# A change to a kernel

A Trainium2 kernel in raw Bass. Each change is traced through the code before it is run; then its result is given, and at the end why.

## The inputs

From the reference program:

~~~python
D_MODEL = 1024
BATCH = 1
SEQ = 512
DEPTH = 1
D_LRU = 1024
LRU_HEADS = 16
LRU_HEAD_DIM = D_LRU // LRU_HEADS
CONV_WIDTH = 4
LRU_C = 8.0
D_POOL = 512
POOL_WINDOWS = (2, 4, 8, 16)
POOL_GROUPS = len(POOL_WINDOWS)
POOL_GROUP_DIM = D_POOL // POOL_GROUPS
D_IN = 2 * D_LRU + D_POOL + 2 * D_MODEL
N_GROUPS = 4
EXPERTS_PER_GROUP = 8
N_EXPERTS = N_GROUPS * EXPERTS_PER_GROUP
TOP_K_EXPERT = 2
D_EXPERT = 512
EXPERT_BLOCK = 256
PLE_DIM = 256
EPS = 1e-6
kernel_name = "hybrid_rglru_pool_hmoe_ple"
_drawn_inputs = setup_inputs
def setup_inputs(seed: int = 0) -> dict:
    key = jax.random.key(seed)
    ks = jax.random.split(key, 32)
    L, D = DEPTH, D_MODEL
    nrm = lambda k, shape, scale: jax.random.normal(k, shape, jnp.float32) * scale
    a_lo, a_hi = 0.9 ** (1.0 / LRU_C), 0.999 ** (1.0 / LRU_C)
    a0 = jax.random.uniform(ks[9], (L, D_LRU), jnp.float32, a_lo, a_hi)
    return {
        "x": nrm(ks[0], (BATCH, SEQ, D), 1.0),
        "p": nrm(ks[1], (DEPTH, BATCH, SEQ, PLE_DIM), 1.0),
        "norm_mix_g": 1.0 + nrm(ks[2], (L, D), 0.05),
        "w_in": nrm(ks[3], (L, D, D_IN), D ** -0.5),
        "conv_w": nrm(ks[4], (L, CONV_WIDTH, D_LRU), CONV_WIDTH ** -0.5),
        "conv_b": nrm(ks[5], (L, D_LRU), 0.02),
        "w_rg": nrm(ks[6], (L, LRU_HEADS, LRU_HEAD_DIM, LRU_HEAD_DIM), LRU_HEAD_DIM ** -0.5),
        "b_rg": nrm(ks[7], (L, D_LRU), 0.02),
        "w_ig": nrm(ks[8], (L, LRU_HEADS, LRU_HEAD_DIM, LRU_HEAD_DIM), LRU_HEAD_DIM ** -0.5),
        "b_ig": nrm(ks[10], (L, D_LRU), 0.02),
        "lru_lambda": jnp.log(a0) - jnp.log1p(-a0),
        "w_pool": nrm(ks[11], (L, POOL_GROUPS, POOL_GROUP_DIM, POOL_GROUP_DIM), POOL_GROUP_DIM ** -0.5),
        "pool_scale": 1.0 + nrm(ks[12], (L, D_POOL), 0.05),
        "w_up_a": nrm(ks[13], (L, D_LRU, D), D_LRU ** -0.5),
        "w_up_b": nrm(ks[14], (L, D_POOL, D), D_POOL ** -0.5),
        "w_out": nrm(ks[15], (L, D, D), D ** -0.5),
        "norm_ffn_g": 1.0 + nrm(ks[16], (L, D), 0.05),
        "w_router_group": nrm(ks[17], (L, D, N_GROUPS), D ** -0.5),
        "b_router_group": nrm(ks[18], (L, N_GROUPS), 0.01),
        "w_router_expert": nrm(ks[19], (L, D, N_EXPERTS), D ** -0.5),
        "b_router_expert": nrm(ks[20], (L, N_EXPERTS), 0.01),
        "w_gate_e": nrm(ks[21], (L, N_EXPERTS, D, D_EXPERT), D ** -0.5),
        "w_up_e": nrm(ks[22], (L, N_EXPERTS, D, D_EXPERT), D ** -0.5),
        "w_down_e": nrm(ks[23], (L, N_EXPERTS, D_EXPERT, D), D_EXPERT ** -0.5),
        "norm_ple_g": 1.0 + nrm(ks[24], (L, D), 0.05),
        "w_ple": nrm(ks[25], (L, PLE_DIM, D), PLE_DIM ** -0.5),
        "w_ple_gate": nrm(ks[26], (L, D, D), D ** -0.5),
        "final_norm_g": 1.0 + nrm(ks[27], (D,), 0.05),
    }
def setup_inputs(seed=0):
    import zlib
    import numpy as np
    out = dict(_drawn_inputs(seed))
    spreads = {}
    factors = {'b_rg': 23.68,
     'b_ig': 17.827,
     'b_router_group': 3.137,
     'b_router_expert': 3.835,
     'norm_ple_g': 6.846}
    for name, (base, spread) in spreads.items():
        noise = np.random.default_rng([zlib.crc32(name.encode()), seed]).standard_normal(out[name].shape)
        drawn = base * np.exp(spread * noise) if base else spread * noise
        out[name] = __import__('jax').numpy.asarray(drawn.astype(out[name].dtype))
    for name, factor in factors.items():
        out[name] = (out[name] * factor).astype(out[name].dtype)
    return out
~~~

## The kernel

This version passes the check below. Parts that the changes do not touch are left out, as marked.

~~~python
from contextlib import ExitStack
import concourse.bass as bass
from concourse import mybir
ALU = mybir.AluOpType
ACT = mybir.ActivationFunctionType
AX = mybir.AxisListType
F32 = mybir.dt.float32
F32R = mybir.dt.float32r
BF16 = mybir.dt.bfloat16
I32 = mybir.dt.int32
U32 = mybir.dt.uint32
P = 128
EPS = 1e-6
LRU_C = 8.0
WINDOWS = (2, 4, 8, 16)
# ... lines 16 to 18 left out
SLOT = 4096
LEAD = 9
C = 64
BIG = 1e30
def build(nc, x, p, norm_mix_g, w_in, conv_w, conv_b, w_rg, b_rg, w_ig, b_ig, lru_lambda, w_pool, pool_scale,
          w_up_a, w_up_b, w_out, norm_ffn_g, w_router_group, b_router_group, w_router_expert, b_router_expert,
          w_gate_e, w_up_e, w_down_e, norm_ple_g, w_ple, w_ple_gate, final_norm_g, out):
    _, S, D = x.shape
    TT = S // P
    KD = D // P
    NX = conv_w.shape[2] // P
    NB = w_up_b.shape[1] // P
    NG = b_router_group.shape[1]
    NE = b_router_expert.shape[1]
# ... lines 33 to 36 left out
    NL = NG + NE
    HALF = D // 2
    FAR = 4096
    PAIRS = NE // 2
    TEAM = 4
    TEAMS = NE // TEAM
    assert NE % 4 == 0 and S == 512 and D == 1024
    loads = [(which, e) for which in range(2) for e in range(2)]
    for first in range(2, NE, 2):
# ... lines 46 to 58 left out
    for n, (kind, first, _) in enumerate(blocks):
# ... lines 60 to 66 left out
    with ctx:
# ... lines 68 to 76 left out
        PAD = WINDOWS[-1]
# ... lines 78 to 133 left out
        def xT(k):
            return (gain, junk)[k // 4][:, k % 4 * TEAM * C:(k % 4 + 1) * TEAM * C]
        def rows_high(i):
            return r2_r[:, i * D:(i + 1) * D].rearrange("p (k q) -> p k q", k=KD)
        def rows_low(i):
            return (r4_r[:, D:2 * D] if i == 0 else r1_r[:, (i - 1) * D:i * D]).rearrange("p (k q) -> p k q", k=KD)
        def h1_by_k(i):
            return h1[:, i, :].rearrange("p (q k) -> p k q", k=KD)
        h1_whole = ring[:, 0, :].rearrange("p (i d) -> p i d", i=TT)
        pick = sb("pick", [P, TT, TEAM, C], F32R)
# ... lines 144 to 157 left out
        before = sb("before", [P, P], BF16)
        ones = sb("ones", [P, P], BF16)
        iota = sb("iota", [P, C])
        fold = sb("fold", [P, NL])
        token = sb("token", [P, TT])
        rcount = sb("rcount", [P, PAD])
# ... lines 164 to 170 left out
        gain_col = sb("gain_col", [P, KD])
# ... lines 172 to 174 left out
        def by_expert(at):
            return at.rearrange("p (i e) -> p i e", i=TT)
        el = by_expert(sig[:, 0:TT * NE])
        cand = by_expert(sig[:, TT * NE:2 * TT * NE])
        routed = by_expert(sig[:, 2 * TT * NE:3 * TT * NE])
        oh1 = by_expert(sig[:, 3 * TT * NE:4 * TT * NE])
# ... lines 181 to 183 left out
        routed_bf = sb("routed_bf", [P, TT, NE], BF16)
        place = sb("place", [P, NE, TT])
        info = sb("info", [P, NE, TT, 3])
        rounds_i = sb("rounds_i", [P, 1], I32)
        row_base = sb("row_base", [P, 1])
# ... lines 189 to 194 stand in the diff
        x_back = [sem(f"x_back{i}") for i in range(TT)]
        small_in = sem("small_in")
        lru_in = sem("lru_in")
# ... lines 198 to 208 left out
        prm_ready = sem("prm_ready")
# ... lines 210 to 275 left out
        rows_low_ready = sem("rows_low_ready")
        pick_ready = sem("pick_ready")
        xT_psum = sem("xT_psum")
        xT_ready = sem("xT_ready")
# ... lines 280 to 327 left out
        def split_high(act, n, h):
            act.wait_ge(half_in[n % 2][h], 16 * sum(1 for m, g in halves if m <= n and m % 2 == n % 2 and g == h))
            nc.scalar.activation(high_half(n, h), whole_half(n, h), ACT.Copy).then_inc(high_ready, 1)
        def split_low(eng, api, n, h):
            eng.wait_ge(high_ready, halves.index((n, h)) + 1)
            api.tensor_tensor(low_half(n, h), whole_half(n, h), high_half(n, h),
                              ALU.subtract).then_inc(low_ready[low_engine[n, h]], 1)
        gate_steps = [(h, slice(k, k + KD // 2)) for h in range(2) for k in (0, KD // 2)]
        def gate_low(dve, step):
            h, ks = gate_steps[step]
            dve.wait_ge(pg_high_ready, step + 1)
            for k in range(ks.start, ks.stop):
                ins = nc.vector.scalar_tensor_tensor(out=gate_part("low", h)[:, k, :], in0=gate_part("whole", h)[:, k, :],
# ... lines 341 to 351 stand in the diff
        def wslot(n, k):
            return expert_slots[n % LEAD].rearrange("p (k f) -> p k f", k=k)
        wple = ring[:, 2, 0:KP * D].rearrange("p (k n) -> p k n", k=KP)
        p_rows = ring[:, 2, KP * D:KP * D + TT * KP * P].rearrange("p (i n) -> p i n", i=TT)
        pT = ring[:, 2, KP * D + TT * KP * P:KP * D + 2 * TT * KP * P].rearrange("p (k t) -> p k t", k=KP)
        def y_back(i, k):
            at = (2 * (i % 2) + k) * D
            return ring[:, 7 - 4 * (i // 2), at:at + D]
# ... lines 360 to 379 left out
        def _(sp):
# ... lines 381 to 384 left out
            def load_expert(n):
                which, e = loads[n]
# ... lines 387 to 391 left out
            def load_part(n, first, last, landed_):
                which, e = loads[n]
                src = (w_gate_e, w_up_e, w_down_e)[which][0, e].rearrange("(p k) n -> p (k n)", p=P)
                part = slice(first * SLOT // 4, last * SLOT // 4)
                sp.dma_start(expert_slots[n % LEAD][:, part], src[:, part]).then_inc(landed_, 16)
            def small_loads():
# ... lines 398 to 410 left out
                sp.dma_start(gain_col[:, :], norm_ffn_g[0].rearrange("(p k) -> p k", p=P)).then_inc(lru_in, 16)
# ... lines 412 to 415 left out
            for n, h in halves:
                kind, first, _ = blocks[n]
# ... lines 418 to 423 left out
                sp.dma_start(whole_half(n, h), dense(w, 4 * h, col0 + first * P)).then_inc(half_in[n % 2][h], 16)
# ... lines 425 to 439 left out
            def load_gate(step):
                h, ks = gate_steps[step]
                sp.dma_start(gate_part("whole", h)[:, ks, :], wg[:, ks, h * HALF:(h + 1) * HALF]).then_inc(pg_in[step], 16)
            rounds = sp.value_load(rounds_i[0:1, 0:1], min_val=1, max_val=S // C)
            final = sp.snap(rounds * PAIRS - PAIRS)
            with sp.Fori(0, rounds) as r:
                n0 = sp.snap(r * PAIRS)
                def wait_expert_read(n):
                    which, e = loads[n]
                    sp.wait_ge((gate_psum, gate_up_psum, y_psum)[which], n0 + (e // 2 + 1))
# ... lines 450 to 479 left out
                with sp.If(n0 < final):
                    for n in range(LEAD):
                        wait_expert_read(max(range(n, 3 * NE, LEAD)))
# ... lines 483 to 489 left out
                with sp.Else():
                    wait_expert_read(max(range(6, 3 * NE, LEAD)))
                    sp.dma_start(p_rows, p[0, 0].rearrange("(i p) n -> p i n", p=P)).then_inc(p_in, 16)
                    sp.dma_start(wple, w_ple[0].rearrange("(k p) n -> p k n", p=P)).then_inc(wple_in, 16)
                    wait_expert_read(max(range(8, 3 * NE, LEAD)))
                    load_gate(0)
            sp.wait_ge(row_free, rounds * PAIRS + 2)
# ... lines 497 to 503 left out
            sp.wait_ge(h1_restored, rounds * TT)
            sp.dma_start(final_gain, final_norm_g.partition_broadcast(P)).then_inc(final_gain_in, 16)
            for q in range(2 * TT - 1):
                i, h = (q // 2, q % 2) if q < 2 * TT - 2 else (TT - 1, 1)
                part = slice(h * HALF, (h + 1) * HALF)
                sp.wait_ge(final_ready, q + 1)
                sp.dma_start(out[0, i * P:(i + 1) * P, part], result(i)[:, part]).then_inc(stored, 16)
            sp.wait_ge(stored, 16 * 2 * TT)
        @block.gpsimd
        def _(pool):
            steps = 0
            def after(ins):
                nonlocal steps
                steps += 1
                ins.then_inc(pool_step, 1)
                pool.wait_ge(pool_step, steps)
# ... lines 520 to 525 left out
            nc.gpsimd.affine_select(out=ident[:, :], in_=ident[:, :], compare_op=ALU.not_equal, fill=1.0, base=0,
                                    pattern=[[-1, P]], channel_multiplier=1).then_inc(const_ready, 1)
            nc.gpsimd.memset(diag[:, :, :, :], 0.0).then_inc(zero_ready, 1)
# ... lines 529 to 535 stand in the diff
            nc.gpsimd.memset(row_base[:, :], float(FAR)).then_inc(const_ready, 1)
            pool.wait_ge(const_ready, 8)
            nc.gpsimd.memset(xbp[:, :, 0:PAD], 0.0).then_inc(pool_step, 1)
            nc.gpsimd.memset(wsum[:, :, 0:PAD], 0.0).then_inc(pool_step, 1)
# ... lines 540 to 542 left out
            after(nc.gpsimd.affine_select(out=fold[:, :], in_=fold[:, :], compare_op=ALU.not_equal, fill=1.0, base=0,
                                          pattern=[[-1, NL]], channel_multiplier=1))
            nc.gpsimd.affine_select(out=fold[:, :], in_=fold[:, :], compare_op=ALU.not_equal, fill=1.0, base=-64,
                                    pattern=[[-1, NL]], channel_multiplier=1).then_inc(fold_ready, 1)
# ... lines 547 to 552 left out
            pool.wait_ge(prm_ready, 2)
            for g, w in enumerate(WINDOWS):
# ... lines 555 to 565 left out
                nc.gpsimd.tensor_tensor(xbp[:, g, PAD:W], dst[:, PAD:W], xbp[:, g, PAD:W],
                                        ALU.subtract).then_inc(pooled, 1)
                pool.wait_ge(pooled, g + 1)
            low(5)
            for i in range(TT - 1):
                if i >= 1:
                    pool.wait_ge(rows_low_ready, i)
                rows_split(pool, nc.gpsimd, i)
            pool.wait_ge(rounds_ready, 1)
            rounds = pool.value_load(rounds_i[0:1, 0:1], min_val=1, max_val=S // C)
# ... lines 576 to 593 left out
        def _(act):
            steps = 0
            def after(ins):
                nonlocal steps
                steps += 1
                ins.then_inc(act_chain, 1)
                act.wait_ge(act_chain, steps)
            act.dma_start(gain[0:1, :], norm_mix_g[0:1, :]).then_inc(gain_in, 16)
            def norm(q, src):
                after(nc.scalar.activation(junk[:, :], src, ACT.Square, accum_out=ssq[:, q:q + 1]))
                nc.scalar.activation(std[:, q:q + 1], ssq[:, q:q + 1], ACT.Sqrt, bias=eps[:, 0:1],
                                     scale=1.0 / D).then_inc(std_done, 1)
            def copy_transposed(q, dst, banks):
# ... lines 607 to 609 left out
                nc.scalar.activation(dst_k, bank[banks[q % 4]][:, :].rearrange("p (k t) -> p k t", k=4),
                                     ACT.Copy).then_inc(ut_ready, 1)
# ... lines 612 to 624 left out
            nc.scalar.activation(spt[:, 1, :], spt[:, 0, :], ACT.Exp, scale=-1.0).then_inc(decay_exp, 1)
            act.wait_ge(lru_in, 16 * 11)
            nc.scalar.activation(diag_high, diag, ACT.Copy).then_inc(diag_high_ready, 1)
            split_high(act, 1, 0)
            def conv_tap(c):
# ... lines 630 to 634 left out
                nc.scalar.activation(xc[:, c % 4, :], bank[t % 4][:, :], ACT.Identity, bias=col(4, c),
                                     scale=tap(3, c)).then_inc(conv_base, 1)
            def xc_split(c):
# ... lines 638 to 640 left out
                nc.scalar.activation(xc_high(c), xc[:, c % 4, :], ACT.Copy).then_inc(xc_high_ready, 1)
# ... lines 642 to 658 left out
            def gelu(c):
# ... lines 660 to 666 left out
                nc.scalar.activation(gel[:, b, :], gel[:, b, :], ACT.Sigmoid, scale=GELU_SCALE).then_inc(gsig_ready, 1)
            def ha_split(c):
# ... lines 669 to 671 left out
                nc.scalar.activation(ha_high(c), ha[:, c, :], ACT.Copy).then_inc(ha_high_ready, 1)
            def pool_scaled(g):
                act.wait_ge(mixed, g + 1)
                nc.scalar.activation(hb_high[:, g, :], bank[4 + g][:, :], ACT.Copy,
                                     scale=prm[:, 8 * NX + g:8 * NX + g + 1]).then_inc(hb_ready, 1)
# ... lines 677 to 687 left out
            def merged_split(j):
                act.wait_ge(merged_sum, j + 1)
                nc.scalar.activation(merged_high[:, j, :], merged[:, j, :], ACT.Copy).then_inc(merged_high_ready, 1)
# ... lines 691 to 718 left out
            def row_norm(i):
                after(nc.scalar.activation(junk[:, :], h1[:, i, :], ACT.Square, accum_out=ssq[:, TT + i:TT + i + 1]))
                nc.scalar.activation(std[:, TT + i:TT + i + 1], ssq[:, TT + i:TT + i + 1], ACT.Sqrt, bias=eps[:, 0:1],
                                     scale=1.0 / D).then_inc(row_std_done, 1)
            def copy_row_half(i, h):
# ... lines 724 to 726 left out
                nc.scalar.activation(h1T(i)[:, 4 * h:4 * h + 4, :],
                                     bank[4 + (2 * i + h) % 3][:, :].rearrange("p (k t) -> p k t", k=4),
                                     ACT.Copy).then_inc(rows_ready, 1)
            def row_high(i):
                nc.scalar.activation(rows_high(i), h1_by_k(i), ACT.Copy).then_inc(rows_high_ready, 1)
            def copy_scores(i):
                act.wait_ge(scores_psum, i + 1)
                nc.scalar.activation(scoresT(i), bank[0][0:64 + NL, i * P:(i + 1) * P], ACT.Copy).then_inc(scores_ready, 1)
            def row_square(i, h):
                half = slice(h * HALF, (h + 1) * HALF)
                at = (2 - h) * TT + i
                return nc.scalar.activation(junk[:, i % 2 * HALF:(i % 2 + 1) * HALF], h1[:, i, half], ACT.Square, accum_out=ssq[:, at:at + 1])
            def second_half_norm(i):
                after(row_square(i, 1))
                nc.scalar.activation(std[:, TT + i:TT + i + 1], ssq[:, TT + i:TT + i + 1], ACT.Sqrt,
                                     bias=std[:, 2 * TT + i:2 * TT + i + 1], scale=1.0 / D).then_inc(row_std_done, 1)
# ... lines 743 to 745 left out
            after(nc.scalar.activation(std[:, 3 * TT - 2:3 * TT], ssq[:, 3 * TT - 2:3 * TT], ACT.Identity, bias=eps[:, 0:1],
                                       scale=1.0 / D))
# ... lines 748 to 764 left out
            nc.scalar.activation(hT[0:64 + NL, 1:3, :],
                                 bank[0][0:64 + NL, (TT - 2) * P:TT * P].rearrange("p (i t) -> p i t", i=2),
                                 ACT.Copy).then_inc(scores_ready, 1)
            row_high(TT - 1)
            act.wait_ge(gdiff_ready, 1)
# ... lines 770 to 775 stand in the diff
                                     scale=gain_col[:, k:k + 1]).then_inc(xT_ready, 1)
            def sigmoid(n0, m):
                act.wait_ge(factor_ready, n0 + (m + 1))
# ... lines 779 to 781 left out
                nc.scalar.activation(sig[:, :], bank[2][:, :], ACT.Sigmoid, scale=factor[:, m, 1:2]).then_inc(sig_ready, 1)
            def scale_y(n0, m):
                act.wait_ge(y_psum, n0 + (m + 1))
                act.wait_ge(row_free, n0 + (m + 1))
                nc.scalar.activation(yrow(m)[:, HALF:D], y_bank(m, 1)[:, :], ACT.Copy, scale=factor[:, m, 0:1]).then_inc(y_stored, 1)
# ... lines 787 to 796 stand in the diff
                        scale_y(n0, 2 * team - 1)
                    sigmoid(n0, 2 * team + 1)
                    if team == 0:
                        scale_y(n0, 0)
# ... lines 801 to 807 stand in the diff
            def gate_high(step):
                h, ks = gate_steps[step]
                act.wait_ge(pg_in[step], 16)
                for k in range(ks.start, ks.stop):
                    ins = nc.scalar.activation(gate_part("high", h)[:, k, :], gate_part("whole", h)[:, k, :], ACT.Copy,
                                               scale=ple_gain_col[:, k:k + 1])
                ins.then_inc(pg_high_ready, 1)
            def copy_ple(q):
                act.wait_ge(ple_psum, q + 1)
                nc.scalar.activation(ple[:, q // 2, (q % 2) * HALF:(q % 2 + 1) * HALF], ple_bank(q)[:, :],
                                     ACT.Copy).then_inc(ple_ready, 1)
            act.wait_ge(pT_psum, 1)
            nc.scalar.activation(pT[:, 0, :], bank[6][:, :], ACT.Copy).then_inc(pT0_ready, 1)
# ... lines 821 to 827 left out
            def gate_sigmoid(q):
# ... lines 829 to 834 left out
                nc.scalar.activation(psig[:, q % 2, 0:width], gate_bank(q)[:, 0:width], ACT.Sigmoid,
                                     scale=rstd[:, 2 * TT + i:2 * TT + i + 1]).then_inc(pg_sig, 1)
# ... lines 837 to 869 left out
            for q in [*range(TT, LAST - 1), LAST]:
# ... lines 871 to 881 left out
                nc.scalar.activation(std[:, n:n + 1], ssq[:, i:i + 1], ACT.Sqrt, bias=rstd[:, i:i + 1],
                                     scale=1.0 / D).then_inc(std_done, 1)
# ... lines 884 to 888 left out
        def _(dve):
            v = nc.vector
            steps = 0
            def after(ins):
                nonlocal steps
                steps += 1
                ins.then_inc(dve_chain, 1)
                dve.wait_ge(dve_chain, steps)
# ... lines 897 to 901 left out
            def uT_split(q, high=uT_high, low=uT_low):
                i, h = q // 2 % TT, q % 2
                dve.wait_ge(ut_ready, q + 1)
                part = slice(4 * h, 4 * h + 4), slice(i * P, (i + 1) * P)
                v.tensor_tensor(low[:, part[0], part[1]], bank[4 + q % 4][:, :].rearrange("p (k t) -> p k t", k=4),
                                high[:, part[0], part[1]], ALU.subtract).then_inc(ut_low, 1)
# ... lines 908 to 920 left out
            v.tensor_copy(prm[:, :], bank[3][:, 0:NV]).then_inc(prm_ready, 1)
            dve.wait_ge(prm_ready, 1)
# ... lines 923 to 927 left out
            after(v.tensor_scalar(spt[:, 3, :], spt[:, 1, :], 2.0, None, ALU.add))
            after(v.reciprocal(spt[:, 3, :], spt[:, 3, :]))
# ... lines 930 to 932 left out
            for odd in (13, 11, 9, 7, 5, 3):
                after(v.scalar_tensor_tensor(out=spt[:, 5, :], in0=spt[:, 5, :], scalar=1.0 / odd, in1=spt[:, 4, :],
                                             op0=ALU.add, op1=ALU.mult))
            after(v.scalar_tensor_tensor(out=spt[:, 5, :], in0=spt[:, 5, :], scalar=1.0, in1=spt[:, 3, :],
# ... lines 937 to 944 stand in the diff
                t = position["xa", c]
                z, y = bank[t % 4], xc[:, c % 4, :]
                dve.wait_ge(conv_base, c + 1)
                for d in (1, 2, 3):
                    ins = v.scalar_tensor_tensor(out=y[:, d:S], in0=z[:, 0:S - d], scalar=tap(3 - d, c), in1=y[:, d:S],
                                                 op0=ALU.mult, op1=ALU.add)
# ... lines 951 to 954 left out
            def xc_split(c):
# ... lines 956 to 958 left out
                v.tensor_tensor(xc_low(c), xc[:, c % 4, :], xc_high(c), ALU.subtract).then_inc(xc_low_ready, 1)
            def lru(c, meanwhile=None):
# ... lines 961 to 963 left out
                v.tensor_scalar(q, t, -1.0, 1.0, ALU.mult, ALU.add).then_inc(sqrt_free, 1)
# ... lines 965 to 973 left out
                v.tensor_tensor_scan(ha[:, c, :], a, t, 0.0, ALU.mult, ALU.add).then_inc(scan_done, 1)
# ... lines 975 to 985 left out
            def ha_split(c):
                dve.wait_ge(ha_high_ready, c + 1)
                v.tensor_tensor(ha_low[:, c, :], ha[:, c, :], ha_high(c), ALU.subtract).then_inc(ha_low_ready, 1)
            def pool_split(g):
                dve.wait_ge(hb_ready, g + 1)
                v.scalar_tensor_tensor(out=hb_low[:, g, :], in0=bank[4 + g][:, :],
                                       scalar=prm[:, 8 * NX + g:8 * NX + g + 1], in1=hb_high[:, g, :], op0=ALU.mult,
                                       op1=ALU.subtract).then_inc(hb_low_ready, 1)
            def merge_up(kind, j):
# ... lines 995 to 999 left out
                else:
# ... lines 1001 to 1003 left out
                    v.tensor_tensor(merged[:, j, :], merged[:, j, :], gate_a(j), ALU.add).then_inc(merged_sum, 1)
            def merged_split(j):
                dve.wait_ge(merged_high_ready, j + 1)
                v.tensor_tensor(merged_low[:, j, :], merged[:, j, :], merged_high[:, j, :],
                                ALU.subtract).then_inc(merged_low_ready, 1)
            def residual(q):
# ... lines 1010 to 1013 left out
                v.tensor_tensor(res, res, bank[t % 4][:, :], ALU.add).then_inc(h1_ready, 1)
# ... lines 1015 to 1027 left out
            def route(half, meanwhile=None):
                at = slice(2 * half, 2 * half + 2)
# ... lines 1030 to 1034 left out
                for i in range(2 * half, 2 * half + 2):
                    ins = v.scalar_tensor_tensor(out=el[:, i, :].rearrange("p (g e) -> p g e", g=NG),
                                                 in0=g4[:, 2, i, :].unsqueeze(2).to_broadcast([P, NG, PG]), scalar=-2 * BIG,
                                                 in1=lg[:, i, NG:NL].rearrange("p (g e) -> p g e", g=NG),
                                                 op0=ALU.mult, op1=ALU.add)
                after(ins)
                first_max(el[:, at, :], NE, t4[:, 2, at], t4[:, 3, at], cand[:, at, :], oh1[:, at, :])
                if meanwhile is not None:
                    residual(meanwhile)
                after(v.scalar_tensor_tensor(out=el[:, at, :], in0=oh1[:, at, :], scalar=-2 * BIG, in1=el[:, at, :],
                                             op0=ALU.mult, op1=ALU.add))
                first_max(el[:, at, :], NE, t4[:, 4, at], t4[:, 5, at], cand[:, at, :], oh2[:, at, :])
                v.tensor_tensor(routed_bf[:, at, :], oh1[:, at, :], oh2[:, at, :], ALU.add).then_inc(routed_ready, 1)
                v.tensor_tensor(routed[:, at, :], oh1[:, at, :], oh2[:, at, :], ALU.add).then_inc(routed_ready, 1)
            def find_places(half):
# ... lines 1050 to 1065 stand in the diff
                    merged_split(tiles[t - 1][1])
                if n + 1 >= FIRST_MERGE and low_engine.get((n + 1, t % 4)) == "vector":
                    split_low(dve, v, n + 1, t % 4)
# ... lines 1069 to 1088 left out
                if ("ua", 0) == (kind, c):
                    dve.wait_ge(lru_in, 16 * 11)
                    v.tensor_tensor(wrt[:, :, :], wrt[:, :, :], gain_col[:, :].unsqueeze(2).to_broadcast([P, KD, NL]),
# ... lines 1092 to 1102 left out
            for i in (TT - 2, TT - 1):
                dve.wait_ge(rows_psum, 2 * i + 2)
                dve.wait_ge(scores_psum, i - 1)
# ... lines 1106 to 1121 stand in the diff
            after(v.tensor_scalar(t4[:, 9, :], t4[:, 7, :], 1.0, None, ALU.add))
            after(v.tensor_tensor(t4[:, 9, :], t4[:, 9, :], t4[:, 8, :], ALU.mult))
            after(v.reciprocal(t4[:, 10, :], t4[:, 9, :]))
            after(v.tensor_tensor(t4[:, 11, :], t4[:, 10, :], t4[:, 7, :], ALU.mult))
            v.tensor_copy(info[:, :, :, 2], rstd[:, TT:2 * TT].unsqueeze(1).to_broadcast([P, NE, TT])).then_inc(info_made, 1)
            info_row = info[:, 0:NE, :, 0].rearrange("p e i -> p i e")
            info_gate = info[:, 0:NE, :, 1].rearrange("p e i -> p i e")
            after(v.tensor_tensor(cand[:, :, :], oh1[:, :, :], bc(t4[:, 10, :], NE), ALU.mult))
            after(v.tensor_tensor(el[:, :, :], oh2[:, :, :], bc(t4[:, 11, :], NE), ALU.mult))
            v.tensor_tensor(info_gate, cand[:, :, :], el[:, :, :], ALU.add).then_inc(info_made, 1)
            v.scalar_tensor_tensor(out=info_row, in0=oh2[:, :, :], scalar=float(S), in1=bc(token[:, :], NE),
                                   op0=ALU.mult, op1=ALU.add).then_inc(info_made, 1)
            def take_info(n0, m):
# ... lines 1135 to 1137 left out
                v.tensor_scalar(row_i[:, m:m + 1], got[:, 0:1], row_base[:, 0:1], None, ALU.add).then_inc(row_ready, 1)
# ... lines 1139 to 1153 left out
            def restore(n0, i):
                dve.wait_ge(gate_up_psum, n0 + PAIRS)
                v.tensor_tensor(h1_whole[:, i, :].rearrange("p (q k) -> p k q", k=KD), rows_high(i), rows_low(i),
                                ALU.add).then_inc(h1_restored, 1)
            dve.wait_ge(rounds_ready, 1)
            rounds = dve.value_load(rounds_i[0:1, 0:1], min_val=1, max_val=S // C)
            with dve.Fori(0, rounds) as r:
                n0 = dve.snap(r * PAIRS)
                for team in range(TEAMS):
                    take_info(n0, 2 * team)
                    take_info(n0, 2 * team + 1)
                    if team == TEAMS - 1:
                        v.tensor_scalar(place[:, :, :], place[:, :, :], -float(C), None, ALU.add).then_inc(next_round, 1)
                        dve.wait_ge(next_round, r + 1)
                    if team < TEAMS - 1:
# ... lines 1169 to 1175 stand in the diff
                            copy_hT(n0, m)
                            for i in range(TT - 1):
                                restore(n0, i)
                        if m >= 1:
                            scale_y(n0, m - 1)
                        if m < PAIRS - 1:
                            copy_hT(n0, m)
                restore(n0, TT - 1)
                scale_y(n0, PAIRS - 1)
            dve.wait_ge(pT_psum, 1)
            v.tensor_copy(pT[:, 1, :], bank[7][:, :]).then_inc(pT1_ready, 1)
            dve.wait_ge(row_free, rounds * PAIRS + 1)
            dve.wait_ge(h1_restored, rounds * TT)
# ... lines 1189 to 1213 left out
            v.reciprocal(rstd[:, 2 * TT:3 * TT], std[:, 2 * TT:3 * TT]).then_inc(h2_rstd_ready, 1)
# ... lines 1215 to 1217 left out
            for q, (i, col0, width) in enumerate(gate_parts):
# ... lines 1219 to 1222 left out
                v.tensor_tensor(h1[:, i, cols], h1[:, i, cols], psig[:, q % 2, 0:width], ALU.add).then_inc(h3_ready, 1)
                if q == TT - 1:
                    dve.wait_ge(half_square, TT)
                    v.tensor_scalar(rstd[:, 0:TT], ssq[:, 3 * TT:4 * TT], 1.0 / D, EPS, ALU.mult,
                                    ALU.add).then_inc(half_bias, 1)
# ... lines 1228 to 1234 left out
                if q == LAST - 1:
                    dve.wait_ge(half_square, TT + 1)
                    dve.wait_ge(half_bias, 1)
                    v.scalar_tensor_tensor(out=rstd[:, i:i + 1], in0=ssq[:, TT:TT + 1], scalar=1.0 / D, in1=rstd[:, i:i + 1],
                                           op0=ALU.mult, op1=ALU.add).then_inc(half_bias, 1)
                elif q >= TT:
# ... lines 1241 to 1248 left out
                    for g in range(2):
                        if (q, g) == (LAST, 0):
                            continue
                        part = slice(g * HALF, (g + 1) * HALF)
                        v.scalar_tensor_tensor(out=result(i)[:, part], in0=h1[:, i, part], scalar=rstd[:, n:n + 1],
                                               in1=final_gain[:, part], op0=ALU.mult, op1=ALU.mult).then_inc(final_ready, 1)
        @block.tensor
        def _(pe):
            def mm(*a, **k):
                return nc.tensor.matmul(*a, **k)
# ... lines 1259 to 1272 left out
            def keep_busy(products, spare=3):
                for _ in range(products):
                    mm(bank[spare][:, 0:P], ones[:, :], before[:, :], start=True, stop=True)
            pe.wait_ge(gain_in, 16)
            for h in range(2):
                mm(bank[h][:, :], ones_row, gain[0:1, h * HALF:(h + 1) * HALF], start=True, stop=True).then_inc(vec_psum, 1)
# ... lines 1279 to 1298 left out
            def mix(g):
# ... lines 1300 to 1302 left out
                mm(bank[4 + g][:, :], wpool[:, g, :], xbp[:, g, PAD:W], start=True, stop=True).then_inc(mixed, 1)
# ... lines 1304 to 1372 left out
            for t, (kind, c) in enumerate(tiles[:LAST_BLOCK]):
                if t == 3:
                    pe.wait_ge(prm_ready, 1)
# ... lines 1376 to 1408 left out
            def gather_k(dst, k, i, parts=(rows_high, rows_low), **flags):
                for part in parts:
                    ins = mm(dst[:, k % 2 * TEAM * C:(k % 2 + 1) * TEAM * C],
                             part(i)[:, k, :],
# ... lines 1413 to 1418 stand in the diff
                        ins = gather_k(bank[4 + k // 2], k, i, start=(i == 0), stop=(i == TT - 1))
                    if k % 2 == 1:
                        ins.then_inc(xT_psum, 1)
            def gather_info(m):
                for i in range(TT):
                    for e in (2 * m, 2 * m + 1):
                        ins = mm(bank[5][e % 2 * C:(e % 2 + 1) * C, m % 2 * 4:m % 2 * 4 + 3], pick[:, i, e % TEAM, :].bitcast(F32),
                                 info[:, e, i, :], start=(i == 0), stop=(i == TT - 1))
                ins.then_inc(info_psum, 1)
# ... lines 1428 to 1434 stand in the diff
                if which == 0 and m >= 1:
                    pe.wait_ge(gated, n0 + m)
# ... lines 1437 to 1444 stand in the diff
                                 start=(k == 0), stop=(k == KD - 1))
                    if (m, which, k) in ((0, 0, KD // 4 - 1), (0, 0, KD // 2 - 1), (0, 1, KD // 2 - 1)):
                        ins.then_inc(part_used, 1)
# ... lines 1448 to 1460 stand in the diff
                    if k in pieces:
                        pe.wait_ge(last_part[pieces[k]], r * 32 + 32)
                    if k == {PAIRS - 2: 2, PAIRS - 1: 3}.get(m, 0):
                        for e in experts:
                            wait_landed(r, load_of[2, e])
                    for h in range(2):
                        for e in experts:
                            ins = mm(y_bank(m, h)[e % 2 * C:(e % 2 + 1) * C, :], hidden_T(m)[:, k, e % 2 * C:(e % 2 + 1) * C],
                                     wslot(load_of[2, e], KF)[:, k, h * HALF:(h + 1) * HALF], start=(k == 0), stop=(k == KF - 1))
                ins.then_inc(y_psum, 1)
            def transpose_hidden(n0, m):
                pe.wait_ge(hidden_ready, n0 + (m + 1))
                for k in range(KF):
# ... lines 1474 to 1486 stand in the diff
            transpose_h1(TT - 2)
            places(0)
# ... lines 1489 to 1493 left out
            keep_busy(4)
            rounds = pe.alloc_register("rounds_of_pe")
# ... lines 1496 to 1560 stand in the diff
                    ins = nc.tensor.transpose(bank[6 + k][:, i * P:(i + 1) * P], p_rows[:, i, k * P:(k + 1) * P], ident[:, :])
            ins.then_inc(pT_psum, 1)
            def transpose_h2(i):
                pe.wait_ge(h2_ready, i + 1)
                for h in range(2):
# ... lines 1566 to 1568 left out
                    for k in range(4):
                        ins = nc.tensor.transpose(bank[4 + q % 4][:, k * P:(k + 1) * P], h1_by_k(i)[:, 4 * h + k, :], ident[:, :])
# ... lines 1571 to 1579 left out
            def ple_gate(q):
                i, col0, width = gate_parts[q]
                h, at = col0 // HALF, slice(col0 % HALF, col0 % HALF + width)
# ... lines 1583 to 1589 left out
                for g in range(2):
                    ks = range(g * KD // 2, (g + 1) * KD // 2)
# ... lines 1592 to 1605 left out
            pe.wait_ge(y_stored, rounds * NE + 2)
            pe.wait_ge(row_ready, rounds * PAIRS)
# ... lines 1608 to 1639 left out
~~~

## The check

Each version is built for the chip and then run in the instruction-level simulator with its race detector on. The run must end, and the outputs must be finite and agree with the reference within bounds. A version can fail by a data race, a semaphore race, a deadlock, NaN or inf, wrong values, a read of memory that it has not written, or a refusal by the build. The simulator fills memory that was never written with NaN and refuses most reads of bytes that still belong to an earlier tile. The race detector takes semaphore waits and drains, with what follows from them, as order. Queue order serves between TensorE's matmuls and transposes, except in the row-tile case below; on another engine it does not order a compute instruction's write after an earlier compute instruction's read, whatever the distance. It also counts as data races, when nothing orders them, two engines on one PSUM bank and 32-partition quadrant, reads included; two matmuls from different row tiles of one tiling mode into one bank and quadrant; and two Pool instructions in which different Q7 cores both read or both write the same 16 partitions, the cores being counted from each operand's start partition. A wait on an engine's compute instruction covers its earlier compute instructions. Most reads of SBUF or PSUM bytes last written under another tensor's name are refused, padding included.

## Change 1, to the kernel above

~~~diff
--- before.py
+++ after.py
@@ -189,6 +189,9 @@
         row_i = sb("row_i", [P, PAIRS], U32)
         factor = sb("factor", [P, PAIRS, 2])
         bank = [ctx.enter_context(nc.psum_tensor(f"bank{b}", [P, 512], F32)) for b in range(8)]
+        GATHERED = KD // 2 * (TEAMS + 1)
+        def first_bank(pair, k):
+            return bank[4 + 2 * pair + k // 4][:, k % 4 * 2 * C:(k % 4 + 1) * 2 * C]
         def y_bank(m, h):
             return bank[h if m < PAIRS - 1 else 4 + h]
         x_in = [sem(f"x_in{i}") for i in range(TT)]
@@ -341,11 +344,12 @@
                                                      scalar=ple_gain_col[:, k:k + 1], in1=gate_part("high", h)[:, k, :],
                                                      op0=ALU.mult, op1=ALU.subtract)
             ins.then_inc(pg_low_ready, 1)
-        def rows_split(eng, api, i):
+        def rows_split(eng, api, i, ks=slice(0, KD)):
             eng.wait_ge(rows_high_ready, i + 1)
             if i >= 1:
                 eng.wait_ge(rows_psum, 2 * i)
-            api.tensor_tensor(rows_low(i), h1_by_k(i), rows_high(i), ALU.subtract).then_inc(rows_low_ready, 1)
+            api.tensor_tensor(rows_low(i)[:, ks, :], h1_by_k(i)[:, ks, :], rows_high(i)[:, ks, :],
+                              ALU.subtract).then_inc(rows_low_ready, 1)
         def lows_at(n, h):
             at = [x for x in halves if low_engine[x] == low_engine[n, h]]
             return low_ready[low_engine[n, h]], at.index((n, h)) + 1
@@ -529,7 +533,7 @@
             nc.gpsimd.affine_select(out=before[:, :], in_=before[:, :], compare_op=ALU.is_gt, fill=0.0, base=0,
                                     pattern=[[1, P]], channel_multiplier=-1).then_inc(const_ready, 1)
             nc.gpsimd.memset(ones[:, :], 1.0).then_inc(const_ready, 1)
-            nc.gpsimd.iota(iota[:, :], pattern=[[1, C]], base=0, channel_multiplier=0,
+            nc.gpsimd.iota(iota[:, :], pattern=[[1, C]], base=1, channel_multiplier=0,
                            allow_small_or_imprecise_dtypes=True).then_inc(const_ready, 1)
             nc.gpsimd.iota(token[:, :], pattern=[[P, TT]], base=-FAR, channel_multiplier=1,
                            allow_small_or_imprecise_dtypes=True).then_inc(const_ready, 1)
@@ -770,6 +774,11 @@
             nc.scalar.activation(g4[:, 3, :, :], g4[:, 0, :, :], ACT.Exp).then_inc(gexp_ready, 1)
             act.wait_ge(ediff_ready, 1)
             nc.scalar.activation(t4[:, 7, :], t4[:, 6, :], ACT.Exp).then_inc(eexp_ready, 1)
+            def copy_first_xT(at, pair, k):
+                act.wait_ge(xT_psum, at + (pair * KD // 2 + k // 2 + 1))
+                experts = slice(pair * 2 * C, (pair + 1) * 2 * C)
+                nc.scalar.activation(xT(k)[:, experts], first_bank(pair, k), ACT.Copy,
+                                     scale=gain_col[:, k:k + 1]).then_inc(xT_ready, 1)
             def copy_xT(at, k):
                 act.wait_ge(xT_psum, at + (k // 2 + 1))
                 nc.scalar.activation(xT(k), bank[4 + k // 2][:, k % 2 * TEAM * C:(k % 2 + 1) * TEAM * C], ACT.Copy,
@@ -787,10 +796,13 @@
             rounds = act.alloc_register("rounds_of_act")
             with act.Fori(0, rounds) as r:
                 n0 = act.snap(r * PAIRS)
+                gathered = act.snap(r * GATHERED)
                 for k in range(KD):
-                    copy_xT(n0 * 2, k)
+                    copy_first_xT(gathered, 0, k)
                 act.wait_ge(rounds_ready, 1)
                 act.reg_load(rounds, rounds_i[0:1, 0:1])
+                for k in range(KD):
+                    copy_first_xT(gathered, 1, k)
                 for team in range(TEAMS):
                     sigmoid(n0, 2 * team)
                     if team >= 1:
@@ -801,7 +813,7 @@
                     if team < TEAMS - 1:
                         act.wait_ge(gate_up_psum, n0 + (2 * team + 2))
                         for k in range(KD):
-                            copy_xT(n0 * 2 + KD // 2 * (team + 1), k)
+                            copy_xT(gathered + KD // 2 * (team + 2), k)
                     if team >= 1:
                         scale_y(n0, 2 * team)
                 scale_y(n0, PAIRS - 1)
@@ -937,8 +949,7 @@
                                          op0=ALU.add, op1=ALU.mult))
             v.scalar_tensor_tensor(out=decay[:, :], in0=spt[:, 5, :], scalar=-LRU_C, in1=spt[:, 2, :],
                                    op0=ALU.mult, op1=ALU.add).then_inc(decay_ready, 1)
-            after(v.tensor_scalar(rcount[:, :], iota[:, 0:PAD], 1.0, None, ALU.add))
-            v.reciprocal(rcount[:, :], rcount[:, :]).then_inc(prm_ready, 1)
+            v.reciprocal(rcount[:, :], iota[:, 0:PAD]).then_inc(prm_ready, 1)
             dve.wait_ge(diag_high_ready, 1)
             v.tensor_tensor(diag_low, diag, diag_high, ALU.subtract).then_inc(diag_low_ready, 1)
             def conv(c):
@@ -1050,16 +1061,15 @@
                 at = slice(2 * half, 2 * half + 2)
                 dve.wait_ge(places_psum, half + 1)
                 dve.wait_ge(routed_ready, 2 * half + 2)
-                after(v.scalar_tensor_tensor(out=cand[:, at, :],
+                after(v.scalar_tensor_tensor(out=place[:, 0:NE, at].rearrange("p e i -> p i e"),
                                              in0=bank[2][:, 2 * half * NE:2 * (half + 1) * NE].rearrange("p (i e) -> p i e", i=2),
                                              scalar=1.0, in1=routed[:, at, :], op0=ALU.add, op1=ALU.mult))
-                after(v.tensor_scalar(place[:, 0:NE, at].rearrange("p e i -> p i e"), cand[:, at, :], -1.0, None, ALU.add))
-                make_pick(0, at)
-            def make_pick(team, at=slice(0, TT)):
+            def make_pick(team, at=slice(0, TT), first=0, last=TEAM):
                 n = at.stop - at.start
-                where = place[:, TEAM * team:TEAM * (team + 1), at].rearrange("p e i -> p i e")
-                v.tensor_tensor(pick[:, at, :, :], iota[:, :].unsqueeze(1).unsqueeze(1).to_broadcast([P, n, TEAM, C]),
-                                where.unsqueeze(3).to_broadcast([P, n, TEAM, C]), ALU.is_equal).then_inc(pick_ready, 1)
+                where = place[:, TEAM * team + first:TEAM * team + last, at].rearrange("p e i -> p i e")
+                v.tensor_tensor(pick[:, at, first:last, :],
+                                iota[:, :].unsqueeze(1).unsqueeze(1).to_broadcast([P, n, last - first, C]),
+                                where.unsqueeze(3).to_broadcast([P, n, last - first, C]), ALU.is_equal).then_inc(pick_ready, 1)
             for t, (kind, c) in enumerate(tiles):
                 n = t // 4
                 if t >= 1 and tiles[t - 1][0] == "ua":
@@ -1106,16 +1116,20 @@
                 v.tensor_copy(h1T(i)[:, 4:8, :],
                               bank[4 + (2 * i + 1) % 3][:, :].rearrange("p (k t) -> p k t", k=4)).then_inc(last_rows_ready, 1)
             find_places(0)
+            make_pick(0, slice(0, 2))
             row_rstd(TT - 2)
             row_rstd(TT - 1)
             route(1)
             v.tensor_tensor(g4[:, 0, :, :], lg[:, :, 0:NG], bc(t4[:, 0, :], NG), ALU.subtract).then_inc(gdiff_ready, 1)
             v.tensor_tensor(t4[:, 6, :], t4[:, 4, :], t4[:, 2, :], ALU.subtract).then_inc(ediff_ready, 1)
             find_places(1)
+            make_pick(0, slice(2, TT), 0, 2)
             dve.wait_ge(rows_low_ready, TT - 1)
-            rows_split(dve, v, TT - 1)
+            rows_split(dve, v, TT - 1, slice(0, KD // 2))
+            rows_split(dve, v, TT - 1, slice(KD // 2, KD))
             after(v.tensor_reduce(t4[:, 0, 0:1], bank[2][:, 4 * NE:5 * NE], AX.X, ALU.max))
             v.tensor_scalar(rounds_i[:, :], t4[:, 0, 0:1], 1.0 / C, 0.5 - 0.5 / C, ALU.mult, ALU.add).then_inc(rounds_ready, 1)
+            make_pick(0, slice(2, TT), 2, TEAM)
             dve.wait_ge(gexp_ready, 1)
             after(v.tensor_reduce(t4[:, 8, :], g4[:, 3, :, :], AX.X, ALU.add))
             dve.wait_ge(eexp_ready, 1)
@@ -1169,7 +1183,8 @@
                         make_pick(team + 1)
                     else:
                         make_pick(0, slice(0, 2))
-                        make_pick(0, slice(2, TT))
+                        make_pick(0, slice(2, TT), 0, 2)
+                        make_pick(0, slice(2, TT), 2, TEAM)
                     for m in (2 * team, 2 * team + 1):
                         make_hidden(n0, m)
                         if m == PAIRS - 1:
@@ -1413,6 +1428,12 @@
                              pick[:, i, :, :].rearrange("p e c -> p (e c)"), start=flags["start"] and part is rows_high,
                              stop=flags["stop"] and part is rows_low)
                 return ins
+            def gather_first(pair, k, i, parts=(rows_high, rows_low), stop=False):
+                for part in parts:
+                    ins = mm(first_bank(pair, k), part(i)[:, k, :],
+                             pick[:, i, 2 * pair:2 * pair + 2, :].rearrange("p e c -> p (e c)"),
+                             start=(i == 0 and k % 4 == 0 and part is rows_high), stop=(stop and k % 4 == 3))
+                return ins
             def gather():
                 for k in range(KD):
                     for i in range(TT):
@@ -1428,7 +1449,7 @@
             def wait_landed(r, n):
                 first, round_ = landed(n)
                 pe.wait_ge(slot_full[n % LEAD], r * round_ + first)
-            def gate_or_up(r, n0, m, which, midway=None):
+            def gate_or_up(r, n0, x0, m, which, midway=None):
                 experts = (2 * m, 2 * m + 1)
                 for e in experts:
                     wait_landed(r, load_of[which, e])
@@ -1437,8 +1458,8 @@
                 if which == 1 and m >= 1:
                     pe.wait_ge(hT_ready, n0 + m)
                 for k in range(KD):
-                    if which == 0 and m % 2 == 0:
-                        pe.wait_ge(xT_ready, n0 * 4 + (4 * m + k + 1))
+                    if which == 0 and (m % 2 == 0 or m == 1):
+                        pe.wait_ge(xT_ready, x0 + ((0, KD)[m] if m < 2 else 4 * m + KD) + k + 1)
                     for e in experts:
                         w = wslot(load_of[which, e], KD)
                         ins = mm(bank[2 + which][e % 2 * C:(e % 2 + 1) * C, :], xT(k)[:, e % TEAM * C:(e % TEAM + 1) * C], w[:, k, :],
@@ -1448,13 +1469,13 @@
                     if midway and k == KD // 2 - 1:
                         midway()
                 ins.then_inc(gate_up_psum if which else gate_psum, 1)
-            def down(r, n0, m):
+            def down(r, n0, x0, m):
                 experts = (2 * m, 2 * m + 1)
                 pe.wait_ge(hT_ready, n0 + (m + 1))
                 if m < PAIRS - 1:
                     pe.wait_ge(y_stored, n0 * 2 + (2 * m + 2))
                 else:
-                    pe.wait_ge(xT_ready, n0 * 4 + KD * TEAMS)
+                    pe.wait_ge(xT_ready, x0 + 2 * GATHERED)
                     pe.wait_ge(row_ready, n0 + PAIRS)
                 pieces = {PAIRS - 2: {0: 0}, PAIRS - 1: {0: 1, 2: 2}}.get(m, {})
                 for k in range(KF):
@@ -1474,13 +1495,13 @@
                     ins = nc.tensor.transpose(bank[3][:, k * P:(k + 1) * P], sig[:, :].rearrange("p (q k) -> p k q", k=KF)[:, k, :],
                                               ident[:, :])
                 ins.then_inc(hT_psum, 1)
-            def team_info(n0, team):
-                pe.wait_ge(xT_ready, n0 * 4 + (KD * team + KD))
+            def team_info(n0, x0, team):
+                pe.wait_ge(xT_ready, x0 + KD * (team + 2))
                 pe.wait_ge(row_ready, n0 + 2 * team)
                 gather_info(2 * team)
                 gather_info(2 * team + 1)
             def gather_next(r, n0, team):
-                pe.wait_ge(pick_ready, r * (TEAMS + 1) + (team + 3))
+                pe.wait_ge(pick_ready, r * (TEAMS + 2) + (team + 4))
                 pe.wait_ge(row_ready, n0 + (2 * team + 2))
                 gather()
             pe.wait_ge(const_ready, 8)
@@ -1496,65 +1517,73 @@
             with pe.Fori(0, rounds) as r:
                 n0 = pe.snap(r * PAIRS)
                 pe.wait_ge(y_stored, n0 * 2 + 2)
-                pe.wait_ge(pick_ready, r * (TEAMS + 1) + 1)
+                x0 = pe.snap(r * (2 * GATHERED))
+                pe.wait_ge(pick_ready, r * (TEAMS + 2) + 1)
                 pe.wait_ge(rows_high_ready, 2)
                 pe.wait_ge(rows_low_ready, 2)
-                for k in range(KD):
-                    for i in range(2):
-                        gather_k(bank[4 + k // 2], k, i, start=(i == 0 and k % 2 == 0), stop=False)
-                keep_busy(4)
+                for pair in range(2):
+                    for k in range(KD):
+                        for i in range(2):
+                            gather_first(pair, k, i)
                 places(1)
                 keep_busy(12)
-                pe.wait_ge(pick_ready, r * (TEAMS + 1) + 2)
+                pe.wait_ge(pick_ready, r * (TEAMS + 2) + 2)
                 pe.wait_ge(rows_high_ready, TT)
                 pe.wait_ge(rows_low_ready, TT - 1)
                 for k in range(KD):
-                    gather_k(bank[4 + k // 2], k, TT - 2, start=False, stop=False)
-                    gather_k(bank[4 + k // 2], k, TT - 1, (rows_high,), start=False, stop=False)
-                pe.wait_ge(rows_low_ready, TT)
+                    gather_first(0, k, TT - 2)
+                    gather_first(0, k, TT - 1, (rows_high,))
                 for k in range(KD):
-                    ins = gather_k(bank[4 + k // 2], k, TT - 1, (rows_low,), start=False, stop=(k % 2 == 1))
+                    if k % 4 == 0:
+                        pe.wait_ge(rows_low_ready, TT + k // 4)
+                    ins = gather_first(0, k, TT - 1, (rows_low,), stop=True)
                     if k % 2 == 1:
                         ins.then_inc(xT_psum, 1)
                 pe.wait_ge(rounds_ready, 1)
-                gate_or_up(r, n0, 0, 0)
+                gate_or_up(r, n0, x0, 0, 0)
                 pe.wait_ge(info_made, 3)
                 pe.wait_ge(y_stored, n0 * 2 + 2)
                 gather_info(0)
                 gather_info(1)
-                gate_or_up(r, n0, 0, 1)
-                gate_or_up(r, n0, 1, 0, midway=lambda: transpose_hidden(n0, 0))
-                gate_or_up(r, n0, 1, 1)
-                down(r, n0, 0)
+                pe.wait_ge(pick_ready, r * (TEAMS + 2) + 3)
+                for k in range(KD):
+                    gather_first(1, k, TT - 2)
+                    ins = gather_first(1, k, TT - 1, stop=True)
+                    if k % 2 == 1:
+                        ins.then_inc(xT_psum, 1)
+                gate_or_up(r, n0, x0, 0, 1)
+                gate_or_up(r, n0, x0, 1, 0, midway=lambda: transpose_hidden(n0, 0))
+                gate_or_up(r, n0, x0, 1, 1)
+                down(r, n0, x0, 0)
                 pe.reg_load(rounds, rounds_i[0:1, 0:1])
                 gather_next(r, n0, 0)
                 transpose_hidden(n0, 1)
                 for team in range(1, TEAMS):
                     last = team == TEAMS - 1
                     if team >= 2:
-                        team_info(n0, team)
+                        team_info(n0, x0, team)
                         transpose_hidden(n0, 2 * team - 1)
-                    gate_or_up(r, n0, 2 * team, 0)
+                    gate_or_up(r, n0, x0, 2 * team, 0)
                     if last:
                         keep_busy(24, 7)
                     if team == 1:
-                        team_info(n0, team)
-                    gate_or_up(r, n0, 2 * team, 1)
+                        team_info(n0, x0, team)
+                    gate_or_up(r, n0, x0, 2 * team, 1)
                     if not last:
                         gather_next(r, n0, team)
-                    down(r, n0, 2 * team - 1)
+                    down(r, n0, x0, 2 * team - 1)
                     transpose_hidden(n0, 2 * team)
-                    gate_or_up(r, n0, 2 * team + 1, 0)
+                    gate_or_up(r, n0, x0, 2 * team + 1, 0)
                     if last:
                         keep_busy(24, 7)
-                    gate_or_up(r, n0, 2 * team + 1, 1)
+                    gate_or_up(r, n0, x0, 2 * team + 1, 1)
                     if not last:
-                        down(r, n0, 2 * team)
+                        down(r, n0, x0, 2 * team)
                 transpose_hidden(n0, PAIRS - 1)
-                down(r, n0, PAIRS - 2)
-                down(r, n0, PAIRS - 1)
+                down(r, n0, x0, PAIRS - 2)
+                down(r, n0, x0, PAIRS - 1)
             rounds = pe.value_load(rounds_i[0:1, 0:1], min_val=1, max_val=S // C)
-            pe.wait_ge(xT_ready, rounds * (KD * TEAMS))
+            pe.wait_ge(xT_ready, rounds * (2 * GATHERED))
             pe.wait_ge(p_in, 16)
             for i in range(TT):
                 for k in range(KP):
~~~

### Trace

1. The hunks in order:
- Alloc: `GATHERED = KD // 2 * (TEAMS + 1)` and `first_bank`, where pair 0 takes banks 4 and 5, pair 1 takes 6 and 7, 128 columns per k.
- `rows_split` gains `ks`; `rows_low_ready` is incremented per call.
- `iota` base goes from 0 to 1.
- ACT: `copy_first_xT`; the first loop is split into pairs; `copy_xT` offsets change.
- DVE: `rcount` comes straight from `iota`; `find_places` writes `place` directly; `make_pick` gains an expert range; its calls are split in the prologue and in the last team.
- PE: `gather_first`, `x0`, new `xT_ready` and `pick_ready` thresholds; the pair 1 gather is placed after `gather_info(1)`.

2. Constants: KD=8, TT=4, NE=32, TEAM=4, TEAMS=8, PAIRS=16, C=64, so GATHERED = 4*9 = 36. `xT_psum` per round: pair 0 gives 4, pair 1 gives 4, seven `gather()` calls give 28, total 36. `xT_ready` per round: 8+8+56 = 72 = `2 * GATHERED`. Both match.

3. Values: does the shifted iota still pick the same slots? `place` is now (count + 1) * routed, and `iota` runs 1..64. Count 0 gives 1 and matches column 0. An unrouted token gives 0 and matches nothing. After subtracting 64, count 64 gives 1, while earlier ones are at or below 0. `rcount` is 1/(1..16), as before. This closes on `base=1`.

4. PSUM flags: `start=(i == 0 and k % 4 == 0 and part is rows_high)`. For pair 0, k=0 clears bank 4 before any other write there, and k=4 clears bank 5. k=1..3 then find clear bits and overwrite, and all later matmuls add. The Trainium skill's PSUM page says the first matmul with the flag clears the bank's bits over its quadrants, not the data, so this idiom holds on disjoint columns. Pair 1 does the same in 6 and 7. `gather_info` starts groups in bank 5, which would clear bits there. By then pair 0 is finished: `gate_or_up(r, n0, x0, 0, 0)` waited for `xT_ready` of x0+8, after ACT read banks 4 and 5. Pair 1's partial sums lie in 6 and 7 and keep their bits.

5. `rows_low_ready`: three from Pool, then DVE waits for 3 and adds two, reaching 5. PE waits TT + k // 4, which is 4 at k=0 and 5 at k=4. The `ks` halves are k 0..3 and 4..7. The counts match, and the second increment covers the second half.

6. `xT_ready` waits in `gate_or_up`: m=0 asks x0+1..x0+8, m=1 asks x0+9..x0+16, m=2 asks 4*2+8 = 16 plus k+1, up to x0+24. The last even m=14 asks 64+8 = 72. `which == 1` of m=0 follows in queue order. `team_info` for team 1 asks x0+24, all of team 1's copies. ACT for team 0's next gather asks `xT_psum` at gathered+8+(k // 2 + 1), right. Pair 1's copies write columns 128..255 of `xT`, while m=0 reads 0..127, which are disjoint.

7. `pick_ready` counts: the prologue adds 3, teams 0..6 add 7, the last team adds 3. Per round that is 10 = TEAMS + 2. `gather_next` for team 0 asks r*10+4, the make_pick(1) increment. For team 6 it asks 10, right. Round 1 asks 11, 12 and 13 at its three waits, also right.

8. Who protects `pick` from being overwritten? DVE per team runs `take_info(n0, 2 * team)`, `take_info(n0, 2 * team + 1)`, then, with only the last-team block between, `make_pick(team + 1)`. `make_pick` contains no wait. Its write for team 0 covers `pick[:, 0:4, 0:4, :]`. The only protection is what `take_info` waits on. Lines 1135 to 1137 are left out, but it reads `got` to make `row_i`, and what it needs from PE is the `gather_info` result signalled by `ins.then_inc(info_psum, 1)`.

9. In the old order PE finished every initial `gather_k` before `gather_info(0)` and `gather_info(1)`, so a wait on `info_psum` covered all earlier readers of `pick`. The new order is:
`gather_info(0)`, `gather_info(1)`, `pe.wait_ge(pick_ready, r * (TEAMS + 2) + 3)`, then for k in 0..7 `gather_first(1, k, TT - 2)` and `gather_first(1, k, TT - 1, stop=True)`.
Each of those reads `pick[:, i, 2:4, :]` for i=2 or 3, 32 matmuls in all, issued after the second `info_psum` increment. That increment cannot cover them.

10. Does another edge order DVE's `make_pick(1)` after these reads? The pair 1 gather signals `xT_psum` 5..8, and those are awaited by ACT in `copy_first_xT`. DVE waits for no such value before `make_pick(1)` in a printed line. `factor_ready` and `row_ready` flow outward from DVE. `make_hidden(n0, 0)`, which could wait on `gate_up_psum` or `sig_ready`, stands after `make_pick`. For the hidden lines of `take_info` to close this, they would need a wait on the new gather, yet the change does not touch them. Old semaphores such as `gate_psum` reach 1 before `gather_info`. A wait on `gate_up_psum` 1 there would circle: ACT's `sigmoid` waits on `factor_ready`, but PE's gate/up 0 does not, so it is not impossible, only without purpose. The necessary protection in the old code was the `info_psum` wait alone.

11. By hand in round 0: PE posts `info_psum` = 2 and starts k=0 of pair 1. DVE wakes, does the small factor and row operations, then writes all of `pick` with team 1's selections. PE is still to read experts 2 and 3 of team 0. Nothing in the printed code makes the write wait, so it is a write after read across two engines, unordered. `gather_next` comes later on PE and does not help. The finding holds in every execution, because round 0 always runs.

12. A second place: `gather_info(1)` reads `pick[:, 2:4, 2:4, :]`, written by the third make_pick. In round 0 `pe.wait_ge(info_made, 3)` covers it, since the third `make_pick` precedes `info_made` on DVE. In round 1 `info_made` is already 3 and only `pick_ready` 12 was awaited; the 13th is awaited after `gather_info(1)`. That is an unordered read after write if a second round runs. Whether one does depends on the routing.

13. Deadlock check: PE's third `pick_ready` wait needs DVE's prologue or the previous round's last team, neither of which needs the pair 1 gather. ACT's `rounds_ready` wait is met by DVE before its third make_pick. No cycle appears.

14. Ranking: the race of steps 9 to 11 is met first, in round 0, between DVE's `make_pick(1)` and PE's pair 1 `gather_first` on `pick`. The race of step 12 is conditional and later. Counts, values and banks otherwise close. The remaining doubt is the three unseen lines of `take_info`. The forecast is a data race in SBUF.

Verdict before the run: it fails with a data race (chance of passing: 6 in 100).

### Result

The version failed with a data race.

~~~text
PsumBankConflict: PSUM bank conflict (core 0): Activation READ(bank4) and the earlier PE WRITE(bank4) both use PSUM bank 4, partitions 0-31, and nothing orders them: the earlier instruction is PE instruction #1639 and engine Activation is only synchronized with PE instructions through #1637.
Prior Instruction I-4578 :  PE Matmult out=[dt.float32@bank4_set+384:[[512, 128], [1, 128]]] in=[dt.float32r@pick_set+768:[[1024, 128], [1, 128]], dt.float32r@r1_rounded0_57_set+2432:[[4096, 128], [1, 128]]] start_tensor_calc=False stop_tensor_calc=True tile_size=(128, 128) tile_position=(0, 0)  update:S[xT_psum]++1
Current Instruction I-1145 : ACT Activation wait:S[xT_psum]>=R[Activation_tmp_1142] out=[dt.float32@gain_set:[[1024, 128], [1, 128]]] in=[dt.float32@bank4_set:[[512, 128], [1, 128]], 0, dt.float32@gain_col_set:[[8, 128], [1, 1]], 0] func=ActivationFunctionType.Copy  update:S[xT_ready]++1
~~~

## Trying a fix

ACT's read of `bank4` is ordered only through PE #1637, while #1639, writing `bank4` from column 384, is the `k` = 3 `rows_low` matmul. `first_bank` now puts four `k` blocks in a bank, but `copy_first_xT` still waits for `k // 2 + 1`, the old rule for two. Count 1 means `k` = 1 is done; `k` = 2 and 3 may still write that bank. Banks 5, 6 and 7 share the slip. ACT needs counts 2 and 4 of each pair; changing its wait preserves PE's increments and later totals.

The trace's separate `pick` hazards also need order: steps 9 to 11 have pair 1 reads after the `info_psum` increments, and step 12 has `gather_info(1)` before `pick_ready` 13. Moving the pair 1 gather ahead of `gather_info(0)` addresses both, if `take_info` waits on `info_psum`, as is likely.

~~~diff
--- before.py
+++ after.py
@@ -776,5 +776,5 @@
             nc.scalar.activation(t4[:, 7, :], t4[:, 6, :], ACT.Exp).then_inc(eexp_ready, 1)
             def copy_first_xT(at, pair, k):
-                act.wait_ge(xT_psum, at + (pair * KD // 2 + k // 2 + 1))
+                act.wait_ge(xT_psum, at + (pair * KD // 2 + k // 4 * 2 + 2))
                 experts = slice(pair * 2 * C, (pair + 1) * 2 * C)
                 nc.scalar.activation(xT(k)[:, experts], first_bank(pair, k), ACT.Copy,
@@ -1542,8 +1542,4 @@
                 pe.wait_ge(rounds_ready, 1)
                 gate_or_up(r, n0, x0, 0, 0)
-                pe.wait_ge(info_made, 3)
-                pe.wait_ge(y_stored, n0 * 2 + 2)
-                gather_info(0)
-                gather_info(1)
                 pe.wait_ge(pick_ready, r * (TEAMS + 2) + 3)
                 for k in range(KD):
@@ -1552,4 +1548,8 @@
                     if k % 2 == 1:
                         ins.then_inc(xT_psum, 1)
+                pe.wait_ge(info_made, 3)
+                pe.wait_ge(y_stored, n0 * 2 + 2)
+                gather_info(0)
+                gather_info(1)
                 gate_or_up(r, n0, x0, 0, 1)
                 gate_or_up(r, n0, x0, 1, 0, midway=lambda: transpose_hidden(n0, 0))
~~~

ACT now waits until all four blocks of a bank are written, so its reads share no bank with PE. Counts stay at 36 and 72 per round. Pair 1 needs only the third pick, which DVE makes without needing `gather_info`, so no cycle appears; `info_psum` then covers its reads before `make_pick(1)`. The remaining risks are a left-out wait on the longer `rows_low_ready` count and whatever `take_info` really awaits. A pass is likelier than not. Chance of passing: 77 in 100.

The patched version stopped with an error in the simulator.

~~~text
RuntimeError: I-4643: start=False matmul into bank6 outside an open accumulation group in that PSUM bank (none started, already stopped, or the data belongs to another group): missing start=True?
~~~

### A second try, on top of the first

The `bank4` conflict is gone: the run gets past ACT's first copies, and a fault that it hid now shows. It is a slip in `gather_first` that the first patch left in place. The message refuses a `start=False` matmul into `bank6`, whose group is no longer open. `bank6` holds pair 1's `k` 0 to 3. At `k` = 3 the call with `TT - 1` and `stop=True` issues `rows_high`, then `rows_low`. `stop=(stop and k % 4 == 3)` ignores `part`, so `rows_high` closes the group and `rows_low` comes after it. Pair 0's final call passes only `rows_low` and escapes; bank 7 would fail at `k` = 7. Stop must fall on `rows_low` alone, as in `gather_k`; mending the helper covers both banks.

~~~diff
--- before.py
+++ after.py
@@ -1433,5 +1433,6 @@
                     ins = mm(first_bank(pair, k), part(i)[:, k, :],
                              pick[:, i, 2 * pair:2 * pair + 2, :].rearrange("p e c -> p (e c)"),
-                             start=(i == 0 and k % 4 == 0 and part is rows_high), stop=(stop and k % 4 == 3))
+                             start=(i == 0 and k % 4 == 0 and part is rows_high),
+                             stop=(stop and k % 4 == 3 and part is rows_low))
                 return ins
             def gather():
~~~

Each of the four banks now gets one start, on its first `rows_high` matmul, and one stop, on its last `rows_low` matmul; for pair 1 those are `k` = 3 and 7. Pair 0's flags are unchanged, and no count or order moves. What remains open lies further along: the left-out lines of `take_info`, and any left-out reader of `rows_low_ready` that expected a total of four. A pass is likely. Chance of passing: 82 in 100.

The patched version passed the check.

The run confirms the bank waits and flags together; the patched version was not run on a chip. It cures the bank conflict. The `stop` edit meets a simulator rule. The `pick` move rests on a guess at `take_info`, and no run tested it alone. "hazards also need order" is likely false for step 12: `y_stored` 34 already holds round 1. Given up: `gather_info` no longer precedes the pair 1 gather.

## Why change 1 failed

The deciding rule, in the stated check and the Trainium skill's PSUM page, goes by bank and quadrant, so disjoint columns do not help. Before the change `copy_xT` used `bank[4 + k // 2]`, so the odd-k signal ended the bank.

A chip would be exposed too: that page reports `PSUM_COLLISION` and wrong data when such accesses overlap. Not run.

The second fault has its own rule: for matmuls issued as in this kernel, the simulator accepts `start=False` only in an open group. By the same page the last-matmul flag has no observable effect on hardware, so the second patch only satisfies the simulator.

The trace in hindsight. Right outcome by a wrong cause. Steps 9 to 11 decided it, on `pick`, and they rest on the left-out lines of `take_info`. The patched version moves the pair 1 gather ahead of `gather_info`; whether `pick` raced before was not run.

Step 10, "would circle", is false, as its own next clause shows: PE reaches `gate_up_psum` 1 without waiting for `factor_ready`.

Step 12, "only `pick_ready` 12 was awaited", is false: round 1 also waits `y_stored` for 16*2+2 = 34. ACT gives 16 per round, so likely DVE's final `scale_y`, issued after the third `make_pick`, is needed; its lines are left out.

Step 14, "Counts, values and banks otherwise close", is false: the wait for a bank's last write was too low. "is met first" is false: the bank 4 conflict was reported. Step 2 checked only totals. Step 4 checked `start` and left `stop` unchecked, where the second run stopped.

To carry over. When a change packs more matmul outputs into one PSUM bank, recheck for each reader on another engine that every matmul write to that bank and quadrant is ordered before or after the read, not only the writes to the columns it reads. For the simulator, check also that a group's stop falls on its last matmul.
